# A change to a kernel

A Trainium2 kernel in raw Bass. Each change is traced through the code before it is run; then its result is given, and at the end why.

## The inputs

From the reference program:

~~~python
D_MODEL = 1024
BATCH = 1
SEQ = 256
DEPTH = 1
CHUNK = 64
D_MIX = D_MODEL
GM_GROUPS = 8
GM_GROUP_DIM = 64
GM_WIDTH = GM_GROUPS * GM_GROUP_DIM
GM_BLOCK = 128
DN_HEADS = 4
DN_HEAD_DIM = 128
DN_WIDTH = DN_HEADS * DN_HEAD_DIM
DN_CONV = 4
D_IN = 2 * GM_WIDTH + 4 * DN_WIDTH + 2 * DN_HEADS
D_FF = 2816
EPS = 1e-6
MEM_LEN = 256
FFN_RES_WEIGHT = 0.5
CONV_A_WIDTH = D_MODEL
CONV_A_K = 3
SSM_D_INNER = 2 * D_MODEL
SSM_HEAD_DIM = 64
SSM_HEADS = SSM_D_INNER // SSM_HEAD_DIM
SSM_GROUPS = 4
SSM_STATE = 128
SSM_CONV_K = 4
SSM_CHUNK = 128
SSM_CONV_CH = SSM_D_INNER + 2 * SSM_GROUPS * SSM_STATE
XATTN_HEADS = 4
XATTN_HEAD_DIM = D_MODEL // XATTN_HEADS
XATTN_SCALE = 1.0 / math.sqrt(XATTN_HEAD_DIM)
IN_SIZES = (CONV_A_WIDTH, CONV_A_WIDTH, CONV_A_WIDTH,
            SSM_D_INNER, SSM_CONV_CH, SSM_HEADS,
            D_MODEL, D_MODEL)
D_IN_PROJ = sum(IN_SIZES)
IN_SPLITS = tuple(int(v) for v in np.cumsum(IN_SIZES)[:-1])
_drawn_inputs = setup_inputs
def setup_inputs(seed=0):
    out = dict(first_inputs(seed))
    for name, value in second_inputs(seed + 1).items():
        if name != "x":
            out[name + "_2"] = value
    return out
def setup_inputs(seed=0):
    import zlib
    import numpy as np
    out = dict(_drawn_inputs(seed))
    spreads = {}
    factors = {'gm_ln_g': 2.677,
     'gm_ln_b': 6.944,
     'ffn1_norm_2': 5.396,
     'mix_norm_2': 2.768,
     'ssm_conv_b_2': 4.702,
     'ssm_d_2': 64.0,
     'ssm_norm_2': 19.15,
     'xattn_norm_2': 8.0,
     'mem_norm_2': 8.0,
     'ffn2_norm_2': 21.521,
     'final_norm_2': 7.933}
    for name, (base, spread) in spreads.items():
        noise = np.random.default_rng([zlib.crc32(name.encode()), seed]).standard_normal(out[name].shape)
        drawn = base * np.exp(spread * noise) if base else spread * noise
        out[name] = __import__('jax').numpy.asarray(drawn.astype(out[name].dtype))
    for name, factor in factors.items():
        out[name] = (out[name] * factor).astype(out[name].dtype)
    return out
~~~

## The kernel

This version passes the check below. Parts that the changes do not touch are left out, as marked.

~~~python
from contextlib import ExitStack
import numpy as np
import concourse.bass as bass
from concourse import mybir
F32 = mybir.dt.float32
F32R = mybir.dt.float32r
BF16 = mybir.dt.bfloat16
ALU = mybir.AluOpType
ACT = mybir.ActivationFunctionType
P = 128
T = 256
NT = T // P
D = 1024
KD = D // P
# ... lines 15 to 28 left out
XH, XDH, MEM = 4, 256, 256
# ... lines 30 to 82 left out
def build(nc, w, out, row_scratch):
# ... lines 84 to 91 left out
    ident = sb("ident", [P, P])
# ... lines 93 to 136 left out
    def cell(name, n, shape, dt=F32, plus=0):
        return nc.alloc_sbuf_tensor_at(name, shape, dt, offset=scratch + n * CELL + plus)
# ... lines 139 to 148 left out
    work = nc.alloc_psum_tensor("work", [P, 4, 512], F32)
# ... lines 150 to 169 left out
    S = Signals(nc, ctx)
    block = ctx.enter_context(nc.Block())
    def wait(eng, s, value, it=None, per=0):
        eng.wait_ge(s, value if it is None else it * per + value)
# ... lines 174 to 180 left out
    def pair(q):
        return [acc[:, 2 * q + t, :] for t in range(NT)]
# ... lines 183 to 194 left out
    def split_hi_first(act, granule, kts, loaded, signal):
        act.wait_ge(loaded, 16)
        act.activation(first_piece(whi, granule, kts), first_piece(raw, granule, kts), ACT.Copy).then_inc(signal, 1)
# ... lines 198 to 201 left out
    def round_first(act, kt):
        act.activation(xT_hi[:, kt, :], x_first[:, kt, :], ACT.Copy, scale=gain[:, 0, kt:kt + 1]).then_inc(xhi_done, 1)
# ... lines 204 to 208 left out
    def split_hi(act, u, i, it=None):
# ... lines 210 to 213 left out
        act.activation(granule(whi, u, i), granule(raw, u, i), ACT.Copy).then_inc(hi_ready, 1)
# ... lines 215 to 219 left out
    def multiply(pe, u, i, xhi, xlo, banks, start, stop, it=None, after_k=None, k0=0):
        wait_lo(pe, u.g + i, it)
        hi, lo = granule(whi, u, i), granule(wlo, u, i)
        kts = u.granules[i]
        for j, kt in enumerate(kts):
            kt -= k0
            for t in range(NT):
                first, last = start and j == 0, stop and j == len(kts) - 1
                mm = triple(pe, banks[t][:, 0:u.n], xhi, xlo, kt, t, hi[:, j, :], lo[:, j, :], first, last)
            if after_k is not None and j in after_k:
                after_k[j]()
        mm.then_inc(gran_done, 1)
# ... lines 232 to 257 left out
    def transpose_x(pe, b, half):
# ... lines 259 to 263 left out
        for k in range(4):
            for t in range(NT):
                bank = work[:, 2 * half + k // 2, :]
                at = (k % 2) * T + t * P
                c = half * 512 + k * P
                tr = pe.transpose(bank[:, at:at + P], source[:, t, c:c + P], ident[:, :])
        tr.then_inc(xt_done, 1)
# ... lines 271 to 288 left out
    def round_xt(act, b, half):
        act.wait_ge(xt_done, 2 * (b - 1) + half + 1)
        for k in range(4):
            kt = 4 * half + k
            act.activation(xT_hi[:, kt, :], xt_tile(half, k), ACT.Copy,
                           scale=gain[:, b, kt:kt + 1]).then_inc(xhi_done, 1)
# ... lines 295 to 328 left out
    def rescale_x(act):
        for t in range(NT):
            act.activation(x[:, t, :], x_gained[:, t, :], ACT.Copy, scale=rstd_final[:, t:t + 1]).then_inc(x_rescaled, 1)
# ... lines 332 to 385 left out
    def ffn_hidden_t(pe, f, c, it=None):
# ... lines 387 to 390 left out
        bank = work[:, c % 2, :]
        for kt in range(2):
            for t in range(NT):
                tr = pe.transpose(bank[:, kt * T + t * P:kt * T + (t + 1) * P],
                                  hidden[:, c % 2, t, kt * P:(kt + 1) * P], ident[:, :])
        tr.then_inc(hidt_done, 1)
# ... lines 397 to 443 left out
    def ffn_scalar(act, f, next_units):
        b = FFN_NORM[f]
        def silu(c, it=None):
# ... lines 447 to 450 left out
            for t in range(NT):
                act.activation(gate_act[:, t, :], ffn_banks(f, c)[t][:, 0:CH], ACT.Silu,
                               scale=rstd[:, t:t + 1]).then_inc(silu_done, 1)
        def round_hidden(c, it=None):
# ... lines 455 to 457 left out
            act.activation(hid_hi[:, at, :].rearrange("p k t -> p (k t)"), work[:, c % 2, :],
                           ACT.Copy).then_inc(hidhi_done, 1)
# ... lines 460 to 662 left out
    def bank(n, k=1):
        return work[:, n, :] if k == 1 else work[:, n:n + k, :].rearrange("p a b -> p (a b)")
    def to_features(pe, src, n):
        for blk in range(4):
            for t in range(NT):
                tr = pe.transpose(work[:, n + blk // 2, (blk % 2) * T + t * P:(blk % 2) * T + (t + 1) * P],
                                  src[:, t, blk * P:(blk + 1) * P], ident[:, :])
        return tr
    def to_tokens(pe, src, n):
        for t in range(NT):
            for blk in range(4):
                tr = pe.transpose(work[:, n + t, blk * P:(blk + 1) * P], src[:, blk, t * P:(t + 1) * P],
# ... lines 675 to 679 left out
    def conv_first(act, n, dst, taps, weight):
        convs["act"] += 1
        for blk in range(4):
            act.activation(dst[:, blk, :], feature_block(n, blk), ACT.Copy,
                           scale=weight(blk, taps - 1)).then_inc(S["tap_ready"], 1)
# ... lines 685 to 719 left out
    def narrow_copy(act, n, count):
        act.wait_ge(S["narrow_product"], count)
        act.activation(narrow_sum[0:2 * n, :], work[0:2 * n, 3, :], ACT.Copy).then_inc(S["narrow_copied"], 1)
# ... lines 723 to 735 left out
    def level_products(pe, level, part):
        for t in range(NT):
# ... lines 738 to 754 left out
            elif level < LEVELS - 1:
                pe.wait_ge(S["inv_ready"], NT * level + t + 1)
                for h in range(H1):
                    tr = pe.transpose(work[:, 2 + t, h * P:(h + 1) * P], inv[:, n + h, :], ident[:, :])
                tr.then_inc(S["invT_product"], 1)
# ... lines 760 to 782 left out
    def m1_tensor(pe):
        at = {}
        def run(name, j, pre=None):
            if pre is not None:
                pre()
            u = units["m1." + name]
            for i in range(2):
                sides = {k: at[(name, i, k)] for k in range(4) if (name, i, k) in at}
                if name == "k":
                    pe.wait_ge(xlo_done, FIRST_XLO + 2 * B_MIX1 + i + 1)
                multiply(pe, u, i, xT_hi, xT_lo, m1_banks(j), i == 0, i == 1, None, sides)
# ... lines 794 to 825 left out
        def low_transposed():
            pe.wait_ge(S["low_ready"], NT)
            for n in range(S8):
                tr = pe.transpose(work[:, 2 + n // H1, (n % H1) * P:(n % H1 + 1) * P], low[:, n, :], ident[:, :])
            tr.then_inc(step("lowT_t"), 1)
# ... lines 831 to 928 left out
        run("v", 2, lambda: pe.wait_ge(S["acc_read"], 1))
        run("gv", 3, lambda: pe.wait_ge(S["acc_read"], 2))
        run("gu", 4, lambda: pe.wait_ge(S["acc_read"], 3))
        run("z", 5, lambda: pe.wait_ge(S["acc_read"], 4))
# ... lines 933 to 939 left out
        multiply(pe, ub, 0, yb_hi, yb_lo, pair(1), False, True, k0=4)
        multiply(pe, ub, 1, yb_hi, yb_lo, pair(0), False, True, None, {1: lambda: transpose_x(pe, B_FFN1, 0)}, k0=4)
    def m1_scalar(act):
        b = B_MIX1
        wt = lambda base: (lambda blk, tap: m1_conv[:, base + blk, tap:tap + 1])
        def evac(name, j, dst, func=ACT.Copy, signal=None):
            wait_unit_done(act, units["m1." + name])
            for t in range(NT):
                act.activation(dst[:, t, :], m1_banks(j)[t], func, scale=rstd[:, t:t + 1]).then_inc(signal, 1)
# ... lines 949 to 956 left out
        act.activation(ba_hi, ba_raw, ACT.Copy).then_inc(step("ba_rounded"), 1)
# ... lines 958 to 972 left out
        act.activation(tanh_b.rearrange(by_t, t=NT), ba[:, :, 0:H1], ACT.Tanh, scale=0.5).then_inc(step("tanh_ready"), 1)
# ... lines 974 to 976 left out
        alink(act.activation(abs_a, abs_a, ACT.Exp, scale=-1.0))
# ... lines 978 to 1002 left out
        for t in range(NT):
            if t == 1:
                act.wait_ge(S["lowT_read"], 1)
            act.activation(flat(lowT[:, H1 * t:H1 * t + H1, :]), bank(2 + t), ACT.Copy).then_inc(S["lowT_ready"], 1)
# ... lines 1007 to 1032 left out
        act.activation(v_new[:, 0, :], bank(2), ACT.Copy).then_inc(S["v_new_ready"], 1)
        act.wait_ge(*once("wT_product"))
        act.activation(minus_wT[:, :], bank(3), ACT.Copy, scale=-1.0).then_inc(S["state_ready"], 1)
        act.wait_ge(*once("state_product"))
        act.activation(state1[:, :], bank(2), ACT.Copy).then_inc(S["state_ready"], 1)
        split_hi(act, units["m1.out_a"], 1)
        act.wait_ge(*once("v_new1_product"))
        act.activation(v_new[:, 1, :], bank(2), ACT.Copy).then_inc(S["v_new_ready"], 1)
        act.wait_ge(*once("ya_t"))
        for j in range(2):
            act.activation(flat(ya_hi[:, 2 * j:2 * j + 2, :]), bank(j), ACT.Copy).then_inc(S["ya_rounded"], 1)
# ... lines 1044 to 1056 left out
        for j in range(2):
            act.activation(flat(yb_hi[:, 2 * j:2 * j + 2, :]), bank(j), ACT.Copy,
                           scale=dn_gain[:, :]).then_inc(S["yb_rounded"], 1)
# ... lines 1060 to 1065 left out
        act.dma_start(gfinal_row[:, :], w["r_final"][0:1, :].broadcast_to([P, D])).then_inc(final1_loaded, 16)
    def m1_vector(dve):
# ... lines 1068 to 1114 left out
        for t in range(NT):
            n = slice(H1 * t, H1 * t + H1)
# ... lines 1117 to 1140 left out
        eye = ident[:, :].rearrange("p (a b) -> p a b", a=1).broadcast_to([P, H1, P])
# ... lines 1142 to 1144 left out
        for t in range(NT):
            n = slice(H1 * t, H1 * t + H1)
            dlink(dve.tensor_tensor(inv[:, n, :], low[:, n, :], m0, ALU.mult))
        dwait(dve)
        for t in range(NT):
            n = slice(H1 * t, H1 * t + H1)
            dve.tensor_tensor(inv[:, n, :], eye, inv[:, n, :], ALU.subtract).then_inc(S["inv_ready"], 1)
        dve.wait_ge(*once("lowT_t"))
        for t in (1, 0):
            n = slice(H1 * t, H1 * t + H1)
# ... lines 1155 to 1160 left out
        for t in range(NT):
            n = slice(H1 * t, H1 * t + H1)
# ... lines 1163 to 1186 left out
        for t in range(NT):
            dve.tensor_tensor(v_beta[:, t, :].rearrange(heads, h=H1), bank(t).rearrange(heads, h=H1),
# ... lines 1189 to 1201 left out
        for t in range(NT):
            n = slice(H1 * t, H1 * t + H1)
            dve.tensor_tensor(flat(attnT[:, n, :]), flat(attnT[:, n, :]), bank(t), ALU.mult).then_inc(S["attnT_ready"], 1)
# ... lines 1205 to 1210 left out
        for t in range(NT):
            dve.tensor_tensor(gm_v[:, t, :].rearrange(groups, g=GM_G), bank(t).rearrange(groups, g=GM_G),
# ... lines 1213 to 1215 left out
        dve.tensor_copy(o1[:, 0, :], bank(3)).then_inc(S["o_raw"], 1)
        dve.wait_ge(S["o_products"], 2)
        dlink(dve.tensor_tensor(o_state[:, :].rearrange(heads, h=H1), bank(3).rearrange(heads, h=H1),
                                over_d(exp_g[:, H1:2 * H1]), ALU.mult))
        for j in range(2):
            dve.wait_ge(S["ya_rounded"], j + 1)
            dve.tensor_tensor(flat(ya_lo[:, 2 * j:2 * j + 2, :]), bank(j),
# ... lines 1223 to 1225 left out
        dve.tensor_tensor(o1[:, 1, :], o_state[:, :], bank(2), ALU.add).then_inc(S["o_raw"], 1)
# ... lines 1227 to 1229 left out
        for t in range(NT):
            for h in range(H1):
                n, c = H1 * t + h, slice(h * P, (h + 1) * P)
# ... lines 1233 to 1236 left out
        for j in range(2):
            dve.wait_ge(S["yb_rounded"], j + 1)
            dve.scalar_tensor_tensor(out=flat(yb_lo[:, 2 * j:2 * j + 2, :]), in0=bank(j), scalar=dn_gain[:, :],
# ... lines 1240 to 1242 left out
        residual_half(dve, B_FFN1, 0, units["m1.out_b"].g + 1, pair(1), 1.0)
        rest_xt(dve, B_FFN1, 0)
        residual_half(dve, B_FFN1, 1, units["m1.out_b"].g + 2, pair(0), 1.0)
# ... lines 1246 to 1324 left out
    HALF = 512
# ... lines 1326 to 1329 left out
    x_tok = [cell(f"x_tok{g}", 5 + g, [P, NT, HALF]) for g in range(SSM_G)]
    gate_a = cell("gate_a", 5, [P, NT, D])
    gate_b = cell("gate_b", 7, [P, NT, D])
    sum_rows = [cell(f"sum_rows{j}", 9 + 2 * j, [P, HPG, T]) for j in range(2)]
    mix = [cell(f"mix{t}", 13 + t, [P, HPG, P]) for t in range(NT)]
    yaT_hi = cell("yaT_hi", 15, [P, KD, T], F32R)
    yaT_lo = cell("yaT_lo", 17, [P, KD, T], F32R)
    mT_hi = cell("mT_hi", 15, [P, KD, T], F32R)
    mT_lo = cell("mT_lo", 17, [P, KD, T], F32R)
    conv_out = cell("conv_out", 19, [P, 4, T])
    cb = cell("cb", 20, [P, NT * SSM_G, P])
    x_end = cell("x_end", 21, [P, HALF])
    y_off = cell("y_off", 21, [P, HALF], plus=2048)
    dt_both = cell("dt_both", 21, [P, KD, 2, SSM_H], F32R)
    dt_hi, dt_lo = dt_both[:, :, 0, :], dt_both[:, :, 1, :]
    dt_raw = cell("dt_raw", 21, [P, KD, SSM_H], plus=2048)
    s2 = cell("s2", 22, [P, 16, NT * SSM_H])
    dx = cell("dx", 23, [P, NT, HALF])
# ... lines 1348 to 1356 left out
    M2 = ["B", "C", "x0", "x1", "x2", "x3", "c0", "v0", "b0", "c1", "v1", "b1", "z0", "z1", "z2", "z3",
          "ga0", "ga1", "gb0", "gb1", "oa0", "oa1", "os0", "os1", "mix0", "mix1",
          "k0a", "k0b", "k1a", "k1b", "q0a", "q0b", "q1a", "q1b", "v0x", "v1x"]
    FEATURE_GRANULES = M2[26:34]
    def m2_banks(name):
        return pair((M2.index(name) + 1) % 2)
    READ_BY_VECTOR = ["v0", "v1", "oa0", "oa1", "os0", "os1"] + FEATURE_GRANULES
# ... lines 1364 to 1373 left out
    def m2_loads(sp):
        for name, tile in (("B", 14), ("C", 15), ("x0", 10), ("x1", 11), ("x2", 12), ("x3", 13),
                           ("c0", 2), ("v0", 4), ("b0", 0), ("c1", 3), ("v1", 5), ("b1", 1),
# ... lines 1377 to 1393 left out
        for name, tile in (("v0", 0), ("v1", 1)):
# ... lines 1395 to 1401 left out
    def m2_tensor(pe):
        at = {}
        def run(name):
            u = units["m2." + name]
            await_banks(pe, name)
            for i in range(2):
                sides = {k: at[(name, i, k)] for k in range(4) if (name, i, k) in at}
                if name == "B":
                    pe.wait_ge(xlo_done, FIRST_XLO + 2 * B_MIX2 + i + 1)
                multiply(pe, u, i, xT_hi, xT_lo, m2_banks(name), i == 0, i == 1, None, sides)
        def features(name, slot, before, signal):
            def go():
                await_read(pe, name)
                for b in before:
                    pe.wait_ge(S[b[0]], b[1])
                to_features(pe, proj[:, slot, :, :], 0).then_inc(S[signal], 1)
            return go
        def B_tokens():
            pe.wait_ge(S["B_act"], 4)
            for g in range(SSM_G):
                tr = pe.transpose(work[:, 2, g * P:(g + 1) * P], B_feat[:, g, 0:P], ident[:, :])
            tr.then_inc(step("B_tok_t"), 1)
# ... lines 1424 to 1431 left out
        def cb_products():
# ... lines 1433 to 1435 left out
            for t in range(NT):
                tok = slice(t * P, (t + 1) * P)
# ... lines 1438 to 1441 left out
        def x_tokens(g):
            def go():
                pe.wait_ge(S["x_act"], 4 * (g + 1))
                if 0 < g < 3:
                    pe.wait_ge(S["x_tok_read"], 2 * g)
                elif g == 0:
                    pe.wait_ge(S["cb_ready"], NT)
                to_tokens(pe, conv_out, 2 if g < 3 else 0).then_inc(S["x_tok_t"], 1)
            return go
        def y_head(g, t):
            for h in range(HPG):
                c = slice(h * SSM_HD, (h + 1) * SSM_HD)
                mm = pe.matmul(work[:, 2, c], mix[t][:, h, :], x_tok[g][:, t, c], start=True, stop=True)
            return mm
        def group_a(g):
            def go():
                if g == 0:
                    pe.wait_ge(S["x_tok_read"], 6)
                else:
                    pe.wait_ge(S["y_ready"], 2 * g)
                pe.wait_ge(S["x_end_ready"], g + 1)
                pe.matmul(work[:, 3, :], B_tok0[:, g * P:(g + 1) * P], x_end[:, :], start=True,
                          stop=True).then_inc(S["state_done"], 1)
                pe.wait_ge(S["mix_ready"], 2 * g + 1)
                y_head(g, 0).then_inc(S["y_diag"], 1)
            return go
        def group_bc(g):
            def go():
                pe.wait_ge(S["state0_ready"], g + 1)
                pe.matmul(work[:, 3, :], C_feat[:, g, P:T], state0[:, :], start=True,
                          stop=True).then_inc(S["y_off_done"], 1)
                pe.wait_ge(S["mix_ready"], 2 * g + 2)
                pe.wait_ge(S["y_ready"], 2 * g + 1)
                y_head(g, 1).then_inc(S["y_diag"], 1)
            return go
        def y_features(g):
            def go():
                pe.wait_ge(S["y_scaled"], NT * (g + 1))
                if g == 0:
                    pe.wait_ge(S["ya_parts"], 2)
                else:
                    pe.wait_ge(S["y2_split"], 4 * g)
                to_features(pe, x_tok[g], 0).then_inc(S["y_t"], 1)
            return go
# ... lines 1486 to 1505 left out
        at[("v1", 0, 1)] = features("b0", 1, [("a_conv", 1)], "b_t")
        at[("b1", 1, 1)] = features("v1", 0, [("ya_parts", 1)], "cv_t")
# ... lines 1508 to 1510 left out
        run("B")
        narrow_tokens(pe, SSM_H, 2, fold[0:2 * SSM_H, 8:8 + SSM_H],
                      lambda t: work[:, 3, SSM_H * t:SSM_H * (t + 1)]).then_inc(step("dt_done"), 1)
        for name in M2[1:20]:
            run(name)
        for half in range(2):
            await_banks(pe, f"oa{half}")
            pe.wait_ge(S["ya_parts"], 2)
            for i in range(2):
                multiply(pe, units[f"m2.oa{half}"], i, yaT_hi, yaT_lo, m2_banks(f"oa{half}"), i == 0, i == 1)
        def m_features(half):
# ... lines 1522 to 1526 left out
            for blk in range(4):
                c = half * HALF + blk * P
                for t in range(NT):
                    tr = pe.transpose(work[:, blk // 2, (blk % 2) * T + t * P:(blk % 2) * T + (t + 1) * P],
                                      gate_a[:, t, c:c + P], ident[:, :])
            tr.then_inc(S["m_t"], 1)
        for half in range(2):
            await_banks(pe, f"os{half}")
            for j in range(2):
                for i in range(2):
# ... lines 1537 to 1539 left out
                    multiply(pe, units[f"m2.os{half}.{j}"], i, y2_hi[g], y2_lo[g], m2_banks(f"os{half}"),
# ... lines 1541 to 1543 left out
        for half in range(2):
            await_banks(pe, f"mix{half}")
            sides = {3: lambda: m_features(1)} if half == 0 else None
            multiply(pe, a, half, mT_hi, mT_lo, m2_banks(f"mix{half}"), True, False, None, sides)
        pe.wait_ge(S["m_split"], 4)
        multiply(pe, b, 0, mT_hi, mT_lo, m2_banks("mix0"), False, True)
        multiply(pe, b, 1, mT_hi, mT_lo, m2_banks("mix1"), False, True)
    def m2_scalar(act):
        b = B_MIX2
        def evac(name, dst, func=ACT.Copy, scale=None):
            wait_unit_done(act, units["m2." + name])
            for t in range(NT):
                act.activation(dst[:, t, :], m2_banks(name)[t], func,
                               scale=rstd[:, t:t + 1]).then_inc(S["act_read"], 1)
# ... lines 1558 to 1578 left out
        act.activation(dt_hi, dt_raw[:, :, :], ACT.Copy).then_inc(step("dt_rounded"), 1)
# ... lines 1580 to 1592 left out
        for t in range(NT):
            act.activation(dt_in[:, t * SSM_H:(t + 1) * SSM_H], work[:, 3, t * SSM_H:(t + 1) * SSM_H], ACT.Copy,
                           scale=rstd[:, t:t + 1]).then_inc(S["dt_scaled"], 1)
# ... lines 1596 to 1598 left out
        alink(act.activation(dt_abs, dt_abs, ACT.Exp, scale=-1.0))
# ... lines 1600 to 1608 left out
        act.activation(B_tok0[:, :], bank(2), ACT.Copy).then_inc(step("B_tok_ready"), 1)
# ... lines 1610 to 1613 left out
        act.activation(sums_T[:, :], work[0:SSM_H, 3, P:P + T], ACT.Copy).then_inc(S["dt_sums_read"], 1)
# ... lines 1615 to 1655 left out
        split("m2.v1", 0)
        group_state(act, 1)
        split("m2.v1", 1)
# ... lines 1659 to 1674 left out
        for g, nxt in enumerate(("z2", "z3", "ga0", "ga1")):
# ... lines 1676 to 1688 left out
            for t in range(NT):
                act.activation(x_tok[g][:, t, :], x_tok[g][:, t, :], ACT.Copy,
                               scale=g_r[:, NT * g + t:NT * g + t + 1]).then_inc(S["y_scaled"], 1)
        act.wait_ge(S["y_t"], 4)
        evac("ga0", gate_a[:, :, 0:HALF], ACT.Sigmoid)
# ... lines 1694 to 1696 left out
        evac("ga1", gate_a[:, :, HALF:D], ACT.Sigmoid)
        split("m2.gb1", 0)
        split("m2.gb1", 1)
        evac("gb0", gate_b[:, :, 0:HALF], ACT.Sigmoid)
        split("m2.oa0", 0)
        split("m2.oa0", 1)
        evac("gb1", gate_b[:, :, HALF:D], ACT.Sigmoid)
# ... lines 1704 to 1713 left out
        for half in range(2):
            for t in range(NT):
                square(act, mem[:, t, half * HALF:(half + 1) * HALF], mem_ss[:, 2 * t + half:2 * t + half + 1])
# ... lines 1717 to 1733 left out
        for t in range(NT):
            act.activation(mem_diag[:, t, :], ident[:, :], ACT.Copy,
                           scale=mem_r[:, t:t + 1]).then_inc(S["mem_diag_ready"], 1)
        split("xa.k0", 1)
        square_x(act, B_XA, 1)
    def group_tokens(act, g):
        act.wait_ge(S["x_tok_t"], g + 1)
        for t in range(NT):
            act.activation(x_tok[g][:, t, :], bank((2 if g < 3 else 0) + t),
                           ACT.Copy).then_inc(S["x_tok_read"], 1)
    def clips(act, g, t):
# ... lines 1745 to 1747 left out
        for h in range(HPG):
            n = t * SSM_H + g * HPG + h
            alink(act.activation(mix[t][:, h, :], sum_rows[g % 2][:, h, t * P:(t + 1) * P], ACT.Relu,
                                 scale=-1.0, bias=csum[:, n:n + 1]))
        await_own(act)
    def decays(act, g, t):
        if g:
            clips(act, g, t)
        act.activation(flat(mix[t]), flat(mix[t]), ACT.Exp, scale=-1.0).then_inc(S["decay2"], 1)
    def group_state(act, g):
        act.wait_ge(S["state_done"], g + 1)
        act.activation(state0[:, :], bank(3), ACT.Copy).then_inc(S["state0_ready"], 1)
    def ya_round(act, half):
        act.wait_ge(S["ya_made"], half + 1)
        act.activation(flat(yaT_hi[:, 4 * half:4 * half + 4, :]), flat(conv_out), ACT.Copy).then_inc(S["ya_rounded2"], 1)
    def y2_round(act, g):
        act.wait_ge(S["y_t"], g + 1)
        for blk in range(4):
            act.activation(y2_hi[g][:, blk, :], feature_block(0, blk), ACT.Copy,
                           scale=ssm_gain[:, 4 * g + blk:4 * g + blk + 1]).then_inc(S["y2_rounded"], 1)
    def m_round(act, half):
        act.wait_ge(S["m_t"], half + 1)
        for j in range(2):
            act.activation(flat(mT_hi[:, 4 * half + 2 * j:4 * half + 2 * j + 2, :]), bank(j),
                           ACT.Copy).then_inc(S["m_rounded"], 1)
    def mem_round(act, half):
        act.wait_ge(S["mem_raw_loaded"], 16)
        wait_unit_done(act, units["m2.os1.1"])
        for k in range(4):
            act.activation(memT_hi[:, 4 * half + k, :], mem_raw[:, 4 * half + k, :], ACT.Copy,
                           scale=mem_gain[:, 4 * half + k:4 * half + k + 1]).then_inc(S["mem_rounded"], 1)
    def m2_vector(dve):
# ... lines 1780 to 1800 left out
        for t in range(NT):
            c = slice(t * SSM_H, (t + 1) * SSM_H)
# ... lines 1803 to 1859 left out
        split("m2.v1")
        outputs_first(dve, 1)
        split("m2.v1", 1)
# ... lines 1863 to 1896 left out
        for half in range(2):
            wait_unit_done(dve, units[f"m2.oa{half}"])
            for t in range(NT):
                c = slice(half * HALF, (half + 1) * HALF)
# ... lines 1901 to 1908 left out
        for half in range(2):
            c = slice(half * HALF, (half + 1) * HALF)
# ... lines 1911 to 1936 left out
    def outputs_first(dve, g):
        dve.wait_ge(S["dx_ready"], g + 1)
        dve.wait_ge(S["y_diag"], 2 * g + 1)
        dve.tensor_tensor(x_tok[g][:, 0, :], bank(2), dx[:, 0, :], ALU.add).then_inc(S["y_ready"], 1)
    def outputs_second(dve, g):
# ... lines 1942 to 1944 left out
        dlink(dve.tensor_tensor(y_off[:, :].rearrange(per_head, h=HPG), bank(3).rearrange(per_head, h=HPG),
# ... lines 1946 to 1950 left out
        dve.tensor_tensor(x_tok[g][:, 1, :], bank(2), y_off[:, :], ALU.add).then_inc(S["y_ready"], 1)
# ... lines 1952 to 1960 left out
    def product_a(dve, half):
        dve.wait_ge(S["b_t"], half + 1)
        for j in range(2):
            c = conv_out[:, 2 * j:2 * j + 2, :]
            dlink(dve.tensor_tensor(flat(c), flat(c), bank(j), ALU.mult))
        dwait(dve)
        dve.sem_inc(S["ya_made"], 1)
    def rest_a(dve, half):
        dve.wait_ge(S["ya_rounded2"], half + 1)
        k = slice(4 * half, 4 * half + 4)
# ... lines 1971 to 1973 left out
        for blk in range(4):
# ... lines 1975 to 1980 left out
    def m_rest(dve, half):
        for j in range(2):
            dve.wait_ge(S["m_rounded"], 2 * half + j + 1)
            k = slice(4 * half + 2 * j, 4 * half + 2 * j + 2)
            dve.tensor_tensor(flat(mT_lo[:, k, :]), bank(j), flat(mT_hi[:, k, :]).bitcast(F32),
                              ALU.subtract).then_inc(S["m_split"], 1)
    def mem_rest(dve, half):
        for k in range(4):
            if k % 2 == 0:
                dve.wait_ge(S["mem_rounded"], 4 * half + k + 2)
            dve.scalar_tensor_tensor(out=memT_lo[:, 4 * half + k, :], in0=mem_raw[:, 4 * half + k, :],
                                     scalar=mem_gain[:, 4 * half + k:4 * half + k + 1],
                                     in1=memT_hi[:, 4 * half + k, :].bitcast(F32), op0=ALU.mult,
                                     op1=ALU.subtract).then_inc(S["mem_split"], 1)
    def m2_pool(pool):
# ... lines 1996 to 2018 left out
        for g, name in enumerate(("z2", "z3", "ga0", "ga1")):
            pool.wait_ge(S["y_squared"], g + 1)
            c = slice(NT * g, NT * (g + 1))
            plink(pool.tensor_scalar(g_r[:, c], g_ss[:, c], 1.0 / HALF, EPS, ALU.mult, ALU.add))
# ... lines 2023 to 2033 left out
        plink(pool.tensor_scalar(mem_r, mem_r, 1.0 / D, EPS, ALU.mult, ALU.add))
# ... lines 2035 to 2039 left out
        act.dma_start(sum_rows[g % 2][:, :, :], everywhere(row_scratch[g * HPG:(g + 1) * HPG, :], HPG)
                      ).then_inc(S[f"rows_loaded{g}"], 16)
    memT = cell("memT", 9, [P, KD, 2, MEM], F32R)
    memT_hi, memT_lo = memT[:, :, 0, :], memT[:, :, 1, :]
    mem_raw = cell("mem_raw", 21, [P, KD, MEM])
    mem_row = cell("mem_row", 13, [P, MEM])
    mem_diag = cell("mem_diag", 14, [P, NT, P])
    mem = cell("mem", 19, [P, NT, D])
    key_feat = cell("key_feat", 2, [P, KD, T])
    value = cell("value", 4, [P, NT, D])
# ... lines 2050 to 2057 stand in the diff
    q_scale = xs_small[:, 4, 0:NT]
    SCALE = XDH ** -0.5
    def xa_tensor(pe):
        def run(unit, name, xhi, xlo, at, waits=(None, None)):
            await_banks(pe, name)
            for i in range(2):
                if waits[i]:
                    pe.wait_ge(*waits[i])
                multiply(pe, units["xa." + unit], i, xhi, xlo, m2_banks(name), i == 0, i == 1, None,
                         {k: at[(i, k)] for k in range(4) if (i, k) in at})
        def run_features(unit, xh, at):
            for i in range(2):
# ... lines 2070 to 2076 left out
                for kt in range(KD):
# ... lines 2078 to 2081 left out
                    for blk in range(2):
                        c = slice(blk * P, (blk + 1) * P)
                        both = xh[:, kt, :, :].rearrange("p a t -> p (a t)")
                        if kt < KD - 1:
                            pe.matmul(banks[blk], hi[:, kt, c], both, start=kt == 0, stop=False)
                        mm = pe.matmul(banks[blk][:, 0:T], lo[:, kt, c], xh[:, kt, 0, :], start=False, stop=False)
                        if kt == KD - 1:
# ... lines 2089 to 2097 left out
        def scores(hp):
            def go():
                pe.wait_ge(S["query_feat_ready"], 2 * (hp + 1))
                pe.wait_ge(S["key_feat_ready"], 2 * (hp + 1))
                if hp:
                    pe.wait_ge(S["probs_ready"], 4)
                for t in range(NT):
                    for h in range(2):
                        for k in range(2):
                            kt = 4 * hp + 2 * h + k
                            mm = pe.matmul(work[:, 2 + t, h * MEM:(h + 1) * MEM],
                                           query_feat[:, kt, t * P:(t + 1) * P], key_feat[:, kt, :],
                                           start=k == 0, stop=k == 1)
                mm.then_inc(S["scores2"], 1)
# ... lines 2112 to 2118 stand in the diff
            return go
        def weighted(hp):
# ... lines 2121 to 2149 stand in the diff
                if half:
                    pe.wait_ge(S["mem_row_read"], 1)
                transpose_x(pe, B_XA, half)
            return go
        run_features("k0", memT, {(0, 4): mem_rows, (0, 7): x_features(0), (1, 3): x_features(1)})
        run_features("k1", memT, {})
# ... lines 2156 to 2168 stand in the diff
    def xa_scalar(act):
        def split(name, i):
            split_hi(act, units["xa." + name], i)
        def evac(unit, name, dst, scale):
            wait_unit_done(act, units["xa." + unit])
            for t in range(NT):
                act.activation(dst[:, t, :], m2_banks(name)[t], ACT.Copy,
                               scale=scale[:, t:t + 1]).then_inc(S["act_read"], 1)
        def low_part(unit, i):
# ... lines 2178 to 2182 left out
            act.activation(proj[:, q, 0, :].rearrange("p (b t) -> p b t", b=2), acc[:, 2 * q:2 * q + 2, T:2 * T],
                           ACT.Copy).then_inc(S["low_parts"], 1)
        def features(signal, n, dst, at, ready):
            act.wait_ge(S[signal], n)
            for j in range(2):
                act.activation(flat(dst[:, at + 2 * j:at + 2 * j + 2, :]), bank(j), ACT.Copy).then_inc(S[ready], 1)
        def softmax(hp):
            act.wait_ge(S["max_ready"], hp + 1)
            for t in range(NT):
                for h in range(2):
                    n = 4 * hp + 2 * t + h
# ... lines 2194 to 2199 stand in the diff
        split("k1", 1)
        round_xt(act, B_XA, 1)
        low_part("k0", 1)
        split("q0", 0)
        low_part("k1", 0)
        split("q0", 1)
        low_part("k1", 1)
        split("q1", 0)
        low_part("q0", 0)
        split("q1", 1)
        low_part("q0", 1)
# ... lines 2211 to 2230 stand in the diff
        u = units["ffn3.up0"]
        split_hi(act, u, 0)
        square_x(act, B_FFN3, 0)
        round_xt(act, B_FFN3, 0)
# ... lines 2235 to 2254 stand in the diff
        def maxima(hp):
            if hp == 0:
                dve.wait_ge(rstd_ready, B_XA + 1)
                dlink(dve.tensor_scalar(q_scale, rstd[:, :], SCALE, None, ALU.mult))
            dve.wait_ge(S["scores2"], hp + 1)
            for t in range(NT):
                dlink(dve.tensor_reduce(row_max[:, 4 * hp + 2 * t:4 * hp + 2 * t + 2],
                                        work[:, 2 + t, :].rearrange("p (h m) -> p h m", h=2),
                                        mybir.AxisListType.X, ALU.max))
            dwait(dve)
            for t in range(NT):
                n = slice(4 * hp + 2 * t, 4 * hp + 2 * t + 2)
                dlink(dve.tensor_scalar(minus_max[:, n], row_max[:, n], q_scale[:, t:t + 1], -1.0, ALU.mult, ALU.mult))
            dwait(dve)
            dve.sem_inc(S["max_ready"], 1)
        def sums(hp):
            dve.wait_ge(S["probs_ready"], 4 * (hp + 1))
            n = slice(4 * hp, 4 * hp + 4)
            dve.reciprocal(inv_sum[:, n], row_sum[:, n]).then_inc(S["inv_sum_ready"], 1)
        def rest(hp):
# ... lines 2275 to 2281 stand in the diff
            q = (M2.index(unit + "ab"[i]) + 1) % 2
            dve.wait_ge(S["low_parts"], g + 1)
            low = proj[:, q, 0, :].rearrange(two, b=2)
            k = slice(4 * int(unit[1]) + 2 * i, 4 * int(unit[1]) + 2 * i + 2)
            if unit[0] == "q":
                dlink(dve.tensor_tensor(query_feat[:, k, :], acc[:, 2 * q:2 * q + 2, 0:T], low, ALU.add))
            else:
                dlink(dve.tensor_tensor(low, acc[:, 2 * q:2 * q + 2, 0:T], low, ALU.add))
            dwait(dve)
# ... lines 2291 to 2293 left out
            else:
                row = mem_row[:, :].rearrange("p (b m) -> p b m", b=1).broadcast_to([P, 2, MEM])
                dve.tensor_tensor(key_feat[:, k, :], low, row, ALU.mult).then_inc(S["key_feat_ready"], 1)
        dve.wait_ge(S["mem_row_done"], 1)
        dve.tensor_copy(mem_row[:, :], work[:, 3, 0:MEM]).then_inc(S["mem_row_read"], 1)
# ... lines 2299 to 2315 left out
        split("v1")
# ... lines 2317 to 2322 left out
        residual_half(dve, B_FFN3, 0, units["xa.o_b"].g + 1, pair(1), 1.0)
        split_lo(dve, units["ffn3.up0"], 0)
        rest_xt(dve, B_FFN3, 0)
        residual_half(dve, B_FFN3, 1, units["xa.o_b"].g + 2, pair(0), 1.0)
    def xa_pool(pool):
        for name in ("k1", "q0", "q1", "v0", "v1", "o_a", "o_b"):
# ... lines 2329 to 2341 left out
    def start_scalar(act):
# ... lines 2343 to 2345 left out
        act.dma_start(ident[:, :], w["c_ident"]).then_inc(ident_loaded, 16)
        act.wait_ge(half_const, 2)
        alink(act.activation(junk[:, 0:NT * H1], minus_half[:, :], ACT.Copy))
# ... lines 2349 to 2380 left out
    def load_x_first(eng, part, kts):
        c = slice(*kts)
# ... lines 2383 to 2387 left out
    def load_x(eng, half):
        c = slice(half * 512, (half + 1) * 512)
        eng.dma_start(x[:, :, c], w["x"][0, :, c].rearrange("(t p) d -> p t d", p=P)).then_inc(x_loaded[half], 16)
    out_tile = cell("out_tile", 14, [P, NT, D])
    FRONT, BACK = slice(0, 512), slice(512, D)
    BACK_BANKS = ffn_banks(3, NCH + 1)
    def finish_vector(dve):
# ... lines 2395 to 2401 left out
        def mean_square(t):
            dve.wait_ge(sq_done, 2 * B_OUT + 2 + t)
            dve.scalar_tensor_tensor(out=msg[:, t:t + 1], in0=ss[:, t, 1:2], scalar=1.0 / D, in1=ms[:, t:t + 1],
# ... lines 2405 to 2415 left out
        dlink(dve.tensor_scalar(ms[:, :], ss[:, :, 0], 1.0 / D, EPS, ALU.mult, ALU.add))
# ... lines 2417 to 2430 left out
    def finish_scalar(act):
# ... lines 2432 to 2437 left out
        for t in range(NT):
            act.wait_ge(rstd_ready, B_OUT + t + 1)
            alink(act.activation(out_tile[:, t, FRONT], out_tile[:, t, FRONT], ACT.Copy, scale=rstd[:, t:t + 1]))
# ... lines 2441 to 2516 left out
def ffn_up_tiles(gate, up):
    both = np.stack([m.reshape(KD, P, NCH, CH) for m in (gate, up)], axis=3)
    return both.transpose(2, 1, 0, 3, 4).reshape(NCH, P, KD * 2 * CH)
def layout(a):
    out = {"x": a["x"], "mem": a["mem_2"]}
    out["t_x"] = a["x"][0].T.reshape(KD, P, T).transpose(1, 0, 2)
# ... lines 2523 to 2531 left out
    out["p_ba"] = a["w_in"][0][:, 6 * 512:].reshape(KD, P, 8).transpose(1, 0, 2)
# ... lines 2533 to 2541 left out
    dt_at = 3 * D + 2 * SSM_IN + 2 * SSM_G * SSM_N
    out["t_m2_in"] = np.concatenate([tiles(w_in[:, :dt_at]), tiles(w_in[:, dt_at + SSM_H:])])
    out["p_dt"] = w_in[:, dt_at:dt_at + SSM_H].reshape(KD, P, SSM_H).transpose(1, 0, 2)
# ... lines 2545 to 2547 left out
    out["t_xa_k"] = tiles(a["w_kv_2"][0][:, :D], 256)
    out["t_xa_v"] = tiles(a["w_kv_2"][0][:, D:])
    out["t_xa_q"] = tiles(a["w_q_2"][0], 256)
    out["t_mem"] = a["mem_2"][0].T.reshape(KD, P, MEM).transpose(1, 0, 2)
    out["p_ssm_conv"] = a["ssm_conv_w_2"][0].reshape(SSM_CONV_K, 24, P).transpose(2, 1, 0)
    out["p_ssm_bias"] = by_partition(a["ssm_conv_b_2"][0])
    out["p_conv_a"] = a["conv_a_w_2"][0].reshape(CONV_A_K, KD, P).transpose(2, 1, 0)
# ... lines 2555 to 2559 left out
def kernel(**inputs):
# ... lines 2561 to 2568 left out
    out = nc.dram_tensor("out", (1, T, D), F32, kind="ExternalOutput").ap()
# ... lines 2570 to 2573 left out
~~~

## The check

Each version is built for the chip and then run in the instruction-level simulator with its race detector on. The run must end, and the outputs must be finite and agree with the reference within bounds. A version can fail by a data race, a semaphore race, a deadlock, NaN or inf, wrong values, a read of memory that it has not written, or a refusal by the build. The simulator fills memory that was never written with NaN and refuses most reads of bytes that still belong to an earlier tile.

## Change 1, to the kernel above

~~~diff
--- before.py
+++ after.py
@@ -2050,8 +2050,7 @@
     query_feat = cell("query_feat", 6, [P, KD, T])
     probs = cell("probs", 13, [P, 2, NT, 512])
     probs_T = cell("probs_T", 15, [P, 2, 4, T])
-    attn = cell("attn", 17, [P, NT, D])
-    attn_both = cell("attn_both", 9, [P, KD, 2, T], F32R)
+    attn_both = cell("attn_both", 17, [P, KD, 2, T], F32R)
     attnT_hi, attnT_lo = attn_both[:, :, 0, :], attn_both[:, :, 1, :]
     xs_small = cell("xs_small", 23, [P, 8, 16])
     row_max, minus_max, row_sum, inv_sum = (xs_small[:, j, :] for j in range(4))
@@ -2112,7 +2111,7 @@
             return go
         def probs_features(hp):
             def go():
-                pe.wait_ge(S["probs_ready"], 4 * (hp + 1))
+                pe.wait_ge(S["probs_scaled"], 4 * (hp + 1))
                 if hp:
                     pe.wait_ge(S["probs_T_ready"], 2)
                 to_features(pe, probs[:, hp, :, :], 0).then_inc(S["probs_t"], 1)
@@ -2121,29 +2120,14 @@
             def go():
                 pe.wait_ge(S["probs_T_ready"], 2 * (hp + 1))
                 await_read(pe, f"v{hp}x")
-                pe.wait_ge(S["attn_ready"], 4) if hp else pe.wait_ge(S["probs_ready"], 8)
-                for t in range(NT):
-                    for h in range(2):
+                pe.wait_ge(S["attn_split"], 2) if hp else pe.wait_ge(S["probs_ready"], 8)
+                for h in range(2):
+                    for blk in range(2):
+                        c = slice((2 * hp + h) * XDH + blk * P, (2 * hp + h) * XDH + (blk + 1) * P)
                         for m in range(NT):
-                            c = slice((2 * hp + h) * XDH, (2 * hp + h + 1) * XDH)
-                            mm = pe.matmul(work[:, 2 + t, h * XDH:(h + 1) * XDH],
-                                           probs_T[:, hp, 2 * h + m, t * P:(t + 1) * P], value[:, m, c],
-                                           start=m == 0, stop=m == NT - 1)
+                            mm = pe.matmul(work[:, 2 + h, blk * T:(blk + 1) * T], value[:, m, c],
+                                           probs_T[:, hp, 2 * h + m, :], start=m == 0, stop=m == NT - 1)
                 mm.then_inc(S["weighted"], 1)
-            return go
-        def attn_features(hp):
-            def go():
-                pe.wait_ge(S["attn_ready"], 4 * (hp + 1))
-                if hp:
-                    pe.wait_ge(S["attn_split"], 2)
-                else:
-                    pe.wait_ge(S["probs_T_ready"], 4)
-                for blk in range(4):
-                    c = hp * HALF + blk * P
-                    for t in range(NT):
-                        tr = pe.transpose(work[:, blk // 2, (blk % 2) * T + t * P:(blk % 2) * T + (t + 1) * P],
-                                          attn[:, t, c:c + P], ident[:, :])
-                tr.then_inc(S["attn_t"], 1)
             return go
         def x_features(half):
             def go():
@@ -2156,13 +2140,13 @@
         run_features("q0", xT, {})
         run_features("q1", xT, {(0, 3): scores(0)})
         run("v0", "v0x", memT_hi, memT_lo, {(0, 1): scores(1), (0, 3): probs_features(0), (1, 3): probs_features(1)})
-        run("v1", "v1x", memT_hi, memT_lo, {(0, 2): weighted(0), (1, 0): attn_features(0)})
+        run("v1", "v1x", memT_hi, memT_lo, {(0, 2): weighted(0)})
         a, b = units["xa.o_a"], units["xa.o_b"]
         pe.wait_ge(S["attn_split"], 2)
         await_read(pe, "v0x")
         multiply(pe, a, 0, attnT_hi, attnT_lo, pair(1), True, False, None, {2: weighted(1)})
         await_read(pe, "v1x")
-        multiply(pe, a, 1, attnT_hi, attnT_lo, pair(0), True, False, None, {1: attn_features(1)})
+        multiply(pe, a, 1, attnT_hi, attnT_lo, pair(0), True, False)
         pe.wait_ge(S["attn_split"], 4)
         multiply(pe, b, 0, attnT_hi, attnT_lo, pair(1), False, True)
         multiply(pe, b, 1, attnT_hi, attnT_lo, pair(0), False, True, None, {1: lambda: transpose_x(pe, B_FFN3, 0)})
@@ -2194,6 +2178,14 @@
                     act.activation(probs[:, hp, t, h * MEM:(h + 1) * MEM], work[:, 2 + t, h * MEM:(h + 1) * MEM],
                                    ACT.Exp, bias=minus_max[:, n:n + 1], scale=q_scale[:, t:t + 1],
                                    accum_out=row_sum[:, n:n + 1]).then_inc(S["probs_ready"], 1)
+        def normalise(hp):
+            act.wait_ge(S["inv_sum_ready"], hp + 1)
+            for t in range(NT):
+                for h in range(2):
+                    n = 4 * hp + 2 * t + h
+                    c = slice(h * MEM, (h + 1) * MEM)
+                    act.activation(probs[:, hp, t, c], probs[:, hp, t, c], ACT.Copy,
+                                   scale=inv_sum[:, n:n + 1]).then_inc(S["probs_scaled"], 1)
         split("k1", 0)
         round_xt(act, B_XA, 0)
         low_part("k0", 0)
@@ -2211,20 +2203,20 @@
         split("v0", 0)
         softmax(0)
         low_part("q1", 0)
+        normalise(0)
         split("v0", 1)
         low_part("q1", 1)
         split("v1", 0)
         softmax(1)
         features("probs_t", 1, probs_T[:, 0, :, :], 0, "probs_T_ready")
+        normalise(1)
         split("v1", 1)
         evac("v0", "v0x", value[:, :, 0:HALF], mem_r)
         features("probs_t", 2, probs_T[:, 1, :, :], 0, "probs_T_ready")
         split("o_a", 0)
         split("o_a", 1)
-        attn_scale(act, 0)
         attn_round(act, 0)
         evac("v1", "v1x", value[:, :, HALF:D], mem_r)
-        attn_scale(act, 1)
         split("o_b", 0)
         attn_round(act, 1)
         split("o_b", 1)
@@ -2235,20 +2227,11 @@
         split_hi(act, u, 1)
         square_x(act, B_FFN3, 1)
         act.dma_start(gfinal2_row[:, :], w["r_final"][1:2, :].broadcast_to([P, D])).then_inc(S["final_row"], 16)
-    def attn_scale(act, hp):
+    def attn_round(act, hp):
         act.wait_ge(S["weighted"], hp + 1)
-        act.wait_ge(S["inv_sum_ready"], hp + 1)
-        for t in range(NT):
-            for h in range(2):
-                n = 4 * hp + 2 * t + h
-                c = (2 * hp + h) * XDH
-                act.activation(attn[:, t, c:c + XDH], work[:, 2 + t, h * XDH:(h + 1) * XDH], ACT.Copy,
-                               scale=inv_sum[:, n:n + 1]).then_inc(S["attn_ready"], 1)
-    def attn_round(act, hp):
-        act.wait_ge(S["attn_t"], hp + 1)
         for j in range(2):
             act.activation(attnT_hi[:, 4 * hp + 2 * j:4 * hp + 2 * j + 2, :],
-                           bank(j).rearrange("p (k t) -> p k t", k=2), ACT.Copy).then_inc(S["attn_rounded"], 1)
+                           bank(2 + j).rearrange("p (k t) -> p k t", k=2), ACT.Copy).then_inc(S["attn_rounded"], 1)
     def xa_vector(dve):
         def split(name):
             split_lo(dve, units["xa." + name], 0)
@@ -2275,7 +2258,7 @@
             for j in range(2):
                 dve.wait_ge(S["attn_rounded"], 2 * hp + j + 1)
                 k = slice(4 * hp + 2 * j, 4 * hp + 2 * j + 2)
-                dve.tensor_tensor(attnT_lo[:, k, :], bank(j).rearrange("p (k t) -> p k t", k=2),
+                dve.tensor_tensor(attnT_lo[:, k, :], bank(2 + j).rearrange("p (k t) -> p k t", k=2),
                                   attnT_hi[:, k, :].bitcast(F32), ALU.subtract).then_inc(S["attn_split"], 1)
         def joined(unit, i):
             g, two = 2 * ("k0", "k1", "q0", "q1").index(unit) + i, "p (b t) -> p b t"
~~~

### Trace

1. The diff, hunk by hunk.
 - Cells: `attn` (cell 17) goes, and `attn_both` moves from cell 9 to cell 17.
 - `probs_features` waits on the new `probs_scaled` instead of `probs_ready`.
 - `weighted` swaps operands and writes `work[:, 2 + h, blk*T...]`. Its hp=1 wait becomes `attn_split` 2. `attn_features` is removed.
 - The v1 and o_a side tables lose their `attn_features` entries.
 - ACT gains `normalise(hp)`, in place on `probs`.
 - `normalise(0)` goes after `low_part("q1", 0)`. `normalise(1)` goes before `split("v1", 1)`. The `attn_scale` calls go.
 - `attn_scale` is removed; `attn_round` waits on `weighted` and reads `bank(2 + j)`.
 - DVE `rest` reads `bank(2 + j)`. No call order on DVE changes.

2. Do the new cells overlap live data? `x_tok` places [2, 512] fp32 per cell, so a cell is 4096 bytes. `attn_both` is 8·2·256·4 = 16384 bytes, cells 17 to 20. `probs` holds 13-14, `probs_T` 15-16, `mem_raw` 21-22 and `xs_small` 23. `mT_lo` (17-18) is last read by the mix multiplies, ahead of `weighted` on PE, and `attn_round` waits for `weighted`. `mem` (19-20) is read by the squares that lead to `mem_r`, which feeds `mem_diag` and then the key and value paths; those precede `weighted`. No live overlap appears. The later `gfinal2_row` DMA follows `square_x(act, B_FFN3, 1)`, after the residual that needs all of o_b.

3. Is the swapped product right? At hp=1, h=0, blk=1, c = 2·256+128 = 640 to 768, feature tile 5. It lands in bank 2, columns 256 to 511. `attn_round(1)` at j=0 stores bank 2 into tiles 4 and 5, so tile 5 matches. At hp=0, h=1, blk=1 the tile is 3, bank 3 second half. Each matmul's contraction runs over 128 memory rows. `probs` column h·256+m·128 becomes block 2h+m in `to_features`, which is what `probs_T[:, hp, 2 * h + m, :]` reads. M is 128 and N is 256 fp32, 1 KiB, inside one bank.

4. Two groups share each bank: does the second `start` spoil the first? The Trainium skill's PSUM page says a first matmul clears written-bits, not data. Block 0 has finished both m trips before block 1 starts, so its sum stays.

5. Scaling: `n = 4 * hp + 2 * t + h` in `normalise` is the index `softmax` uses for `row_sum`. The Exp writes of `probs` and `row_sum` are ordered by `probs_ready` 4(hp+1), which `sums` waits for before `inv_sum_ready`. ACT therefore reads completed bytes. A row scale before the product equals the old scale after it.

6. PSUM reuse. `weighted(0)` waits for `probs_ready` 8, so ACT has read scores(1) in banks 2 and 3, and DVE's maxima precede that through `max_ready`. `weighted(1)` waits for `attn_split` 2, the two DVE reads of those banks, each after its ACT read. `transpose_x(pe, B_FFN3, 0)` uses banks 0 and 1. Their last readers are the `probs_T` copies, covered by `probs_T_ready` 4 in `weighted(1)`. The removed waits leave no hole there. Value halves are covered by `await_read(pe, f"v{hp}x")`.

7. `probs_scaled` goes 0 to 4 to 8, ACT only, with waits for 4 and 8. `S[...]` names such as `f"rows_loaded{g}"` are built where used; the class is left out. One name is added and two are dropped.

8. Can ACT now block? ACT order is `softmax(0)`, `low_part("q1",0)`, `normalise(0)`, `split("v0",1)`, `low_part("q1",1)`, `split("v1",0)`, `softmax(1)`, `features(1)`, `normalise(1)`, `split("v1",1)`. Formerly `inv_sum_ready` was first needed after `split("o_a", 1)`. Now `normalise(0)` needs `sums(0)` before DVE's `joined("q1", 1)`, and `normalise(1)` needs `sums(1)`.

9. Does DVE reach `sums(1)` without needing `split("v1", 1)`? DVE's `split("v1")` takes both granules in one call, as its definition begins with `split_lo(..., 0)`. Its second part needs ACT's `hi_ready` for v1 granule 1. If `sums(1)` follows `split("v1")`, DVE waits for ACT's split, and ACT waits in `normalise(1)` for DVE. The calls are left out, so only the line numbers speak.

10. The body begins with the `mem_row_done` wait. Between the `mem_row` copy (to 2298) and `split("v1")` at 2316 stand 17 lines, 2299 to 2315. ACT's order forces into them eight `joined` calls, two `maxima`, the splits of k1, q0, q1 and v0, and probably two `rest_xt` for B_XA. That makes 16, which leaves room for one more. After `split("v1")` stand six lines, 2317 to 2322: two `rest` calls and the splits of o_a and o_b make four, which leaves two. One call per line would put at most one `sums` early and so `sums(1)` after `split("v1")`. The old code had no reason to place it sooner. This is inference, since the calls may be written otherwise.

11. Under that placement, DVE holds at `hi_ready` for v1 granule 1 and ACT holds at `inv_sum_ready` 2. PE holds at `probs_features(1)` waiting for `probs_scaled` 8. Nothing else increments these. Placing `sums(0)` after `joined("q1", 1)` would close a similar cycle earlier, through `low_part("q1", 1)`.

12. Weighing: data layout, banks, cells and scaling all close on printed lines. The open place is the unchanged DVE order against the far earlier `inv_sum_ready` waits. Line counts favour `sums(1)` behind `split("v1")`, which would stop on every schedule. The forecast is a deadlock, held with moderate confidence because the deciding calls are not printed. If it passes, the riskiest access is `normalise`'s in-place write of `probs`, closed by `pe.wait_ge(S["probs_scaled"], 4 * (hp + 1))`.

Verdict before the run: it deadlocks (chance of passing: 42 in 100).

### Result

The version passed the check. It also gave the right result on a Trainium2 chip.

## Why change 1 passed

A near version failed with a data race:

~~~text
RaceCondition: Single-core race (core 0)
WRITE(attn_both_172) without proper synchronization with prior op READ(memT_162) which is PE instruction #5241, but this WRITE is only synchronized with PE instructions through #5239.
Prior Instruction I-9652 :  PE Matmult out=[dt.float32@acc_set:[[2048, 128], [1, 512]]] in=[dt.float32r@wlo_84_set+1536:[[8192, 128], [1, 512]], dt.float32r@memT_162_set+1536:[[4096, 128], [1, 128]]] start_tensor_calc=False stop_tensor_calc=False tile_size=(128, 128) tile_position=(0, 0) 
[cut]
~~~

From that version to this one:

~~~diff
--- before.py
+++ after.py
@@ -2051,5 +2051,5 @@
     probs = cell("probs", 13, [P, 2, NT, 512])
     probs_T = cell("probs_T", 15, [P, 2, 4, T])
-    attn_both = cell("attn_both", 9, [P, KD, 2, T], F32R)
+    attn_both = cell("attn_both", 17, [P, KD, 2, T], F32R)
     attnT_hi, attnT_lo = attn_both[:, :, 0, :], attn_both[:, :, 1, :]
     xs_small = cell("xs_small", 23, [P, 8, 16])
~~~

The easiest break was where the result is stored. `weighted(0)` hangs at `(0, 2)` of `v1`, so three k-tiles of granule 0 are issued before it and kt 3 still follows. `attn_round(0)` now waits only for `weighted` 1 before it writes tiles 0 to 3 of `attn_both`.

`memT` takes cells 9 to 12 (16384 bytes), still read by `v1`. In the near version `attn_both` sat at cell 9 too, with the same `[P, KD, 2, 256]` layout. The message names a READ of `memT_162` at element 1536 = 3·512, which is kt 3, in PE instruction #5241, while the WRITE is synchronised only through #5239. That fits this overlap exactly. `cell("attn_both", 17, ...)` moves the write to cells 17 to 20, outside `memT`.

In the passing kernel before the change, `attn_round(0)` waited for `attn_t`, raised by `attn_features(0)` at `(1, 0)`. By then granule 0, tiles 0 to 3, was finished, so cell 9 was safe.

The deciding rule comes from code and message: a write needs a wait covering the last read of the same bytes by another engine. At cell 17, `mT_lo` is read by mix multiplies earlier on PE than `weighted`; the Trainium skill states that matmuls complete in program order. The chip run was also right.

The trace in hindsight. Step 9 went wrong. It said DVE's `split("v1")` "takes both granules in one call" and needs `hi_ready` for granule 1. The printed body is one line, `split_lo(dve, units["xa." + name], 0)`, with `def maxima(hp)` directly after it, and `xa_pool` has its own loop over names including `"v1"`. DVE needs only granule 0, and ACT issues `split("v1", 0)` before `softmax(1)` and `normalise(1)`. So the cycle in steps 10 and 11 through granule 1 does not exist, wherever `sums(1)` stands. Counting omitted lines proved nothing. The separate worry in step 11 about `sums(0)` and `joined("q1", 1)` was a supposed placement; the passing run shows no such cycle.

Step 2 cleared the main new tenants of cell 17 but never asked why the buffer left cell 9, where `memT` was still being read. Step 6 said the removed waits leave no hole in banks 0 and 1, but looked only at PSUM: the removed `attn_t` wait had also guarded `memT` in SBUF.

To carry over. When a stage is removed and its consumer now waits on an earlier signal, recheck every SBUF buffer that consumer overwrites against reads issued after that signal. Before claiming a cycle through a helper, read its printed body to see which granules it handles.
